# A change to a kernel

A Trainium2 kernel in raw Bass. Each change is traced through the code before it is run; then its result is given, and at the end why.

## The inputs

From the reference program:

~~~python
D_MODEL = 1024
BATCH = 1
SEQ = 512
DEPTH = 2
N_A_LAYERS = DEPTH // 2
N_B_LAYERS = DEPTH - N_A_LAYERS
HEAD_DIM = 64
RWKV_HEADS = D_MODEL // HEAD_DIM
DECAY_LORA = 64
AAA_LORA = 64
GATE_LORA = 160
ATTN_HEADS = D_MODEL // HEAD_DIM
KV_HEADS = 4
GROUP = ATTN_HEADS // KV_HEADS
WINDOW = 128
BLOCK = 128
D_FF = 2816
CONV_WIDTH = 3
RMS_EPS = 1e-6
GN_EPS = 64e-5
NEG_INF = -1e30
CHUNK = 64
Q_BLOCK = 128
N_BUCKETS = 32
MAX_DISTANCE = 128
A_HEADS = 4
A_HEAD_DIM = 64
A_V_DIM = 2 * A_HEAD_DIM
A_WIDTH = A_HEADS * A_V_DIM
B_HEADS = 8
B_HEAD_DIM = 64
B_WIDTH = B_HEADS * B_HEAD_DIM
IDX_HEADS = 8
IDX_DIM = 64
TOPK_MAX = 256
BIAS_HEADS = A_HEADS + B_HEADS
L0_WIDTH = A_WIDTH + B_WIDTH
L0_SIZES = (A_HEADS * 2 * A_HEAD_DIM, A_HEADS * 2 * A_HEAD_DIM, A_WIDTH,
            B_WIDTH, B_HEAD_DIM, B_HEAD_DIM,
            IDX_HEADS * IDX_DIM, IDX_DIM, IDX_HEADS,
            L0_WIDTH)
L0_COLS = sum(L0_SIZES)
C_HEADS = 16
C_NOPE = 64
C_ROPE = 32
C_V = 64
def setup_inputs(seed=0):
    out = dict(first_inputs(seed))
    for name, value in second_inputs(seed + 1).items():
        if name != "x":
            out[name + "_2"] = value
    return out
def setup_inputs(seed=0):
    import zlib
    import numpy as np
    out = dict(_drawn_inputs(seed))
    spreads = {}
    factors = {'w_decay1': 8.0,
     'w_decay2': 8.0,
     'sinks': 8.0,
     'conv_b': 3.357,
     'rel_bias_2': 3.871,
     'e_norm_2': 8.0,
     'e_lam_q1_2': 8.0,
     'e_lam_k1_2': 8.0,
     'e_lam_q2_2': 8.0,
     'e_lam_k2_2': 8.0,
     'e_subln_2': 8.0,
     'o_norm_2': 8.0,
     'o_q_norm_2': 8.0,
     'o_kv_norm_2': 8.0,
     'final_norm_2': 2.829}
    for name, (base, spread) in spreads.items():
        noise = np.random.default_rng([zlib.crc32(name.encode()), seed]).standard_normal(out[name].shape)
        drawn = base * np.exp(spread * noise) if base else spread * noise
        out[name] = __import__('jax').numpy.asarray(drawn.astype(out[name].dtype))
    for name, factor in factors.items():
        out[name] = (out[name] * factor).astype(out[name].dtype)
    return out
~~~

## The kernel

This version passes the check below. Parts that the changes do not touch are left out, as marked.

~~~python
from contextlib import ExitStack
import numpy as np
import concourse.bass as bass
from concourse import mybir
F32 = mybir.dt.float32
I32 = mybir.dt.int32
ALU = mybir.AluOpType
ACT = mybir.ActivationFunctionType
AX = mybir.AxisListType
P = 128
T = 512
D = 1024
KT = D // P
DFF = 2816
FT = DFF // P
HD = 64
CH = 64
NC = T // CH
PAIRS = D // (2 * HD)
QB = T // P
TOPK = min(256, T // 4)
# ... lines 22 to 74 left out
    at, n = {}, 0
    for name, a in parts.items():
        at[name] = (n, a.shape[1])
        n += a.shape[1]
    return at, np.concatenate([np.asarray(a, np.float32) for a in parts.values()], 1)
# ... lines 80 to 101 left out
LO, HI = slice(0, T // 2), slice(T // 2, T)
class Steps:
    def __init__(self, sem, names):
        self.sem, self.names, self.next = sem, names, 0
        self.index = {n: i for i, n in enumerate(names)}
        assert len(self.index) == len(names)
    def at(self, turn, name):
        return turn * len(self.names) + (self.index[name] + 1)
    def done(self, instruction, name):
        assert self.names[self.next % len(self.names)] == name, (self.names[self.next % len(self.names)], name)
        self.next += 1
        instruction.then_inc(self.sem, 1)
class Counts:
    def __init__(self, sem, turns):
        self.sem, self.next = sem, 0
        self.steps = [(turn, n) for turn, names in enumerate(turns) for n in names]
        self.value = {x: i + 1 for i, x in enumerate(self.steps)}
    def at(self, turn, name):
        return self.value[turn, name]
    def done(self, instruction, name):
        assert self.steps[self.next][1] == name, (self.steps[self.next], name)
        self.next += 1
        instruction.then_inc(self.sem, 1)
class Turns:
    def __init__(self, sem, names, before=0):
        self.sem, self.names, self.before, self.next = sem, names, before, 0
    def at(self, layer, i, s, name):
        n = len(self.names)
        return i * (2 * n) + ((layer * SEVENS + s + self.before) * n + self.names.index(name) + 1)
    def done(self, instruction, name):
        assert self.names[self.next % len(self.names)] == name, name
        self.next += 1
        instruction.then_inc(self.sem, 1)
class Kernel:
    def __init__(self, nc, ctx, ins, out):
        self.nc, self.ins, self.out, self.ctx = nc, ins, out, ctx
        self.arena = ctx.enter_context(nc.sbuf_tensor("arena", [P, ARENA], F32))
        self.ps = ctx.enter_context(nc.psum_tensor("banks", [P, 8, T], F32))
# ... lines 140 to 145 left out
    def sem(self, name):
        return self.ctx.enter_context(self.nc.semaphore(name))
    def at(self, off, *shape):
        n = int(np.prod(shape))
        assert off + n <= ARENA, (off, shape)
        v = self.arena[:, off:off + n]
        return v if len(shape) == 1 else v.rearrange(
            "p (a b) -> p a b", a=shape[0]) if len(shape) == 2 else v.rearrange(
            "p (a b c) -> p a b c", a=shape[0], b=shape[1])
# ... lines 155 to 157 left out
    def der(self, col, n=1):
        return self.arena[:, DER0 + col:DER0 + col + n] if isinstance(col, int) \
            else self.arena[:, bass.ds(col + DER0, n)]
# ... lines 161 to 210 left out
class TimeMix:
# ... lines 212 to 233 left out
        at = k.at
# ... lines 235 to 238 left out
        self.factor, self.var = at(SM0, QB), at(SM0 + QB, QB)
# ... lines 240 to 260 left out
        k, ps, V, S = self.k, self.k.ps, self.start_dve, self.start_pe
# ... lines 262 to 265 left out
        pe.wait_ge(V.sem, V.at(0, "r3"))
# ... lines 267 to 276 left out
        k, ps, V = self.k, self.k.ps, self.start_dve
# ... lines 278 to 292 left out
        k, A, V = self.k, self.start_act, self.start_dve
# ... lines 294 to 301 left out
        ps, S = self.k.ps, self.start_pe
# ... lines 303 to 306 left out
        ps, S = self.k.ps, self.start_pe
# ... lines 308 to 311 left out
        ps, S = self.k.ps, self.start_pe
# ... lines 313 to 315 left out
        k, V, A = self.k, self.start_dve, self.start_act
        def own(name):
            dve.wait_ge(V.sem, V.at(0, name))
# ... lines 319 to 326 left out
        for name, mix, cols in (("mu_w", 1, slice(0, HD)), ("mu_a", 4, slice(HD, P))):
# ... lines 328 to 330 left out
        dve.wait_ge(A.sem, A.at(0, "root"))
        V.done(dve.tensor_scalar(v, k.ps[:, 6, 0:QB], 1.0 / D, RMS_EPS, ALU.mult, ALU.add), "var")
# ... lines 333 to 352 left out
        for name, mix, out in (("k", 2, self.xk), ("g", 5, self.xg), ("r", 0, self.xr), ("v", 3, self.xv)):
# ... lines 354 to 368 left out
    def dense_tensor(self, pe, n, first, end):
        k, ps, A = self.k, self.k.ps, self.early_act
# ... lines 371 to 380 left out
        for j in range(first, end):
# ... lines 382 to 393 left out
            elif j == 8:
# ... lines 395 to 400 left out
                if n >= 2:
                    pe.wait_ge(self.tail_dve.sem, self.tail_dve.at(n - 2, "normed"))
# ... lines 403 to 454 left out
    def turned_tensor(self, pe, n, names):
        source = {"V": "V", "B": "BC", "K": "KC"}
# ... lines 457 to 465 left out
    def opening_tensor(self, pe, n):
        ps, S, V, E, A = self.k.ps, self.level_pe, self.level_dve, self.early_dve, self.early_act
# ... lines 468 to 470 left out
        if n:
            pe.wait_ge(self.scan_dve.sem, self.scan_dve.at(n - 1, "r1"))
# ... lines 473 to 483 left out
        self.turned_tensor(pe, n, ("V", "B"))
# ... lines 485 to 498 left out
    def levels_tensor(self, pe, n, fill):
        ps, S, V, A = self.k.ps, self.level_pe, self.level_dve, self.level_act
# ... lines 501 to 507 left out
        def inverse(lv, g, i):
# ... lines 509 to 546 left out
        ps, S, V, ar, vt = self.k.ps, self.level_pe, self.level_dve, self.ar[n % 2], self.by_chunk(self.t["VT"])
        pe.wait_ge(V.sem, V.at(n, "gram_k1"))
        pe.wait_ge(self.turned_act.sem, self.turned_act.at(n, "V"))
# ... lines 550 to 563 left out
        ps, S, V, A, L = self.k.ps, self.scan_pe, self.scan_dve, self.scan_act, self.level_dve
# ... lines 565 to 570 left out
        def at(c):
            return slice(c * CH, c * CH + CH)
# ... lines 573 to 627 left out
    def out_tensor(self, pe):
# ... lines 629 to 632 left out
        if t == 0:
            if m % 2 == 0:
                pe.wait_ge(k.landed[m // 2], 16 * (TURN["w_o"] + 1))
            if m < 2:
                pe.wait_ge(self.level_dve.sem, self.level_dve.at(PAIRS - 1, f"gram_k{m}"))
            if m == 3:
                pe.wait_ge(self.tail_dve.sem, self.tail_dve.at(PAIRS - 2, "normed"))
        pe.wait_ge(self.tail_dve.sem, self.tail_dve.at(t, "gated"))
        o = (m % 2 * KT + t) * P
        ins = pe.matmul(k.ps[:, self.OUT_BANK[m], :], k.ring[m // 2][:, o:o + P], k.h[:, t, :], start=t == 0, stop=False)
# ... lines 643 to 696 left out
    def early_scalar(self, act, n, names):
        k, ps, t = self.k, self.k.ps, self.t
        A, D_, V, S = self.early_act, self.dense_pe, self.early_dve, self.side_pe
        def since(steps, n, name):
            if n >= 0:
                act.wait_ge(steps.sem, steps.at(n, name))
# ... lines 703 to 748 left out
        w, bank = {"turned": (0, 5), "rhs": (1, 7)}[name]
# ... lines 750 to 755 left out
    def y_scalar(self, act, n):
        A, V = self.tail_act, self.tail_dve
        act.wait_ge(self.scan_pe.sem, self.scan_pe.at(n, "y"))
        if n:
            act.wait_ge(V.sem, V.at(n - 1, "normed"))
        A.done(act.activation(self.t["Y"], self.k.ps[:, 7, :], ACT.Copy), "y")
        A.done(act.activation(self.t["YSQ"], self.k.ps[:, 7, :], ACT.Square), "y_square")
    def y_root_scalar(self, act, n):
        act.wait_ge(self.tail_pe.sem, self.tail_pe.at(n, "var"))
# ... lines 765 to 771 left out
        S, A, c = self.level_pe, self.level_act, slice(4 * g, 4 * g + 4)
# ... lines 773 to 777 left out
        V, A, c = self.level_dve, self.level_act, slice(4 * g, 4 * g + 4)
# ... lines 779 to 829 left out
    def early_vector(self, dve, n, names):
        k, ps, t, A, V, S = self.k, self.k.ps, self.t, self.early_act, self.early_dve, self.side_pe
        by_chunk, ar = self.by_chunk, self.ar[n % 2]
        r, v = self.key_root, self.key_var
        def own(name):
            dve.wait_ge(V.sem, V.at(n, name))
        def ready(name):
            dve.wait_ge(A.sem, A.at(n, name))
        def since(steps, n, name):
            if n >= 0:
                dve.wait_ge(steps.sem, steps.at(n, name))
# ... lines 841 to 894 left out
        k, ps, S, V = self.k, self.k.ps, self.level_pe, self.level_dve
        def own(name):
            dve.wait_ge(V.sem, V.at(n, name))
# ... lines 898 to 905 left out
        V.done(dve.tensor_tensor(self.t[f"BON{n % 2}"], ps[:, 3, :], self.t["V"], ALU.mult), "bonus")
# ... lines 907 to 920 left out
        k, ps, S, V = self.k, self.k.ps, self.level_pe, self.level_dve
# ... lines 922 to 943 left out
        ps, S, V, ar = self.k.ps, self.scan_pe, self.scan_dve, self.ar[n % 2]
# ... lines 945 to 959 left out
        k, ps, t, V = self.k, self.k.ps, self.t, self.tail_dve
        r, v = self.y_root, self.y_var
        def own(name):
            dve.wait_ge(V.sem, V.at(n, name))
# ... lines 964 to 1025 left out
def stream(sp, k, name, first=0, end=None):
    slabs, width = STREAM[name]
    def slab(i, s, source):
        sp.wait_ge(k.used[s], i + TURN[name])
        sp.dma_start(k.ring[s][:, 0:width], source).then_inc(k.landed[s], 16)
    if end is None:
        with sp.Fori(0, slabs // 2) as i:
            for s in range(2):
                slab(i, s, k.ins[name][bass.ds(2 * i + s, 1), :, :].rearrange("a p n -> p (a n)"))
    else:
        for j in range(first, end):
            slab(j // 2, j % 2, k.ins[name][j, :, :])
TILES = {"w_o": 4, "o_attn": 4, "e_in": 26, "e_o": 8, "o_in": 24, "o_o": 8}
BASE = {}
_n = 0
# ... lines 1041 to 1047 stand in the diff
        self.summed, self.copied = k.sem("tile_summed"), k.sem("tile_copied")
    def start(self, act):
        act.drain().then_inc(self.copied, 4)
    def slab(self, pe, name, i, s, source, tiles=2, kt=KT, ready=None):
        k, base = self.k, BASE[name]
        pe.wait_ge(k.landed[s], i * 16 + (TURN[name] + 1) * 16)
        for m in range(tiles):
            j = (s * tiles + m) % 4
            pe.wait_ge(self.copied, i * (2 * tiles) + (base + s * tiles + m + 1))
            for t in range(kt):
                if ready and m == 0:
                    ready(t)
                ins = pe.matmul(k.ps[:, j, :], k.ring[s][:, (m * kt + t) * P:(m * kt + t + 1) * P],
                                source[:, t, :], start=t == 0, stop=t == kt - 1)
# ... lines 1062 to 1073 stand in the diff
                                start=i == 0, stop=i == KT - 1)
                if i == 0 and m == 0:
                    k.begun(ins, 0)
                if i == KT - 1:
                    ins.then_inc(self.summed, 1)
    def tensor_begun(self, pe, mix):
        k, name = self.k, "w_o"
        assert not mix.out_left
        pe.wait_ge(mix.tail_dve.sem, mix.tail_dve.at(PAIRS - 1, "gated"))
# ... lines 1083 to 1090 left out
    def tensor_halves(self, pe, name, source, bridge, n, loaded=None):
# ... lines 1092 to 1115 left out
    def landed_tensor(self, pe, name, n):
        pe.wait_ge(self.k.landed[n % 2], 16 * (TURN[name] + n // 2 + 1))
        return self.k.ring[n % 2], n % 2
    def free_tensor(self, pe, name, j):
        pe.wait_ge(self.copied, BASE[name] + j + 1)
    def tile_tensor(self, pe, name, j, ring, m, slot, ready=None, fill=None):
# ... lines 1122 to 1200 left out
class Down:
    ORDER = [1, 0, 3, 2, 5, 4, 7, 6]
    def __init__(self, k, up):
# ... lines 1204 to 1207 left out
        self.products, self.parts, self.weights, self.joined = (
            Counts(k.sem(f"down_{n}"), 2 * [x, x, x, y]) for n, x, y in zip(("products", "parts", "weights", "joined"), names, last))
# ... lines 1210 to 1216 left out
    def tensor(self, pe, layer, bridge, n):
        k, ps, up = self.k, self.k.ps, self.up
        S, A, W, J = self.products, self.parts, self.weights, self.joined
        name, actv = f"down{layer}", self.actv
        gated, crossed = 2 + layer * FT, layer * FT * 2
        last = FT // 2 - 1
        def product(n, bank, w, x, first, waits=None, after=None):
            for t in range(FT // 2):
                if waits:
                    waits(t)
                ins = pe.matmul(ps[:, bank, LO], w[:, t, :], x[:, t, :], start=first and t == 0, stop=t == last,
                                skip_group_check=not first)
                if after:
                    after(ins, t)
            S.done(ins, n)
# ... lines 1232 to 1234 left out
        for q in range(4):
            turn = 4 * layer + q
            one, two = self.raw(0, 0), self.raw(0, 1)
            def even_ready(t):
                if q == 0 and t in (0, last):
                    pe.wait_ge(up.used, gated + FT - (1 if t else 3))
            def odd_ready(t):
                if q == 0 and t in (0, last):
                    pe.wait_ge(up.used, gated + FT - (0 if t else 2))
# ... lines 1244 to 1288 left out
    def part_scalar(self, act, turn, name):
        product, bank, until = {"p1": ("P1", 0, "c11"), "u2": ("P6", 0, "c12"), "p5": ("P5", 1, "c22"), "u3": ("P7", 0, "c22")}[name]
        S, A, J = self.products, self.parts, self.joined
        act.wait_ge(S.sem, S.at(turn, product))
# ... lines 1293 to 1318 left out
    def weights_vector(self, dve, layer, q):
        k, S, W, turn = self.k, self.products, self.weights, 4 * layer + q
        a11, a12, a21, a22 = (self.raw(row, odd) for row in range(2) for odd in range(2))
        for slot in range(2):
            dve.wait_ge(k.landed[slot], (TURN[f"down{layer}"] + q + 1) * 16)
        for name, x, y, op, own, use in (("S1", a21, a22, ALU.add, None, "P5"), ("S2", self.s["S1"], a11, ALU.subtract, "S1", "P6"),
                                         ("S3", a11, a21, ALU.subtract, None, "P7"),
                                         ("S4", a12, self.s["S2"], ALU.subtract, "S2", "P3")):
# ... lines 1327 to 1332 left out
        ps, S, A, J, o = self.k.ps, self.products, self.parts, self.joined, bridge.o[n]
# ... lines 1334 to 1351 left out
    def late_vector(self, dve, layer, bridge, n, name):
        ps, S, J, o, turn = self.k.ps, self.products, self.joined, bridge.o[n], 4 * layer + 3
        if name == "P5":
            dve.wait_ge(S.sem, S.at(turn, "P5"))
# ... lines 1356 to 1403 left out
class Bridge:
    def __init__(self, k, lin, down):
        self.k, self.lin, self.down = k, lin, down
# ... lines 1407 to 1409 left out
        self.root = k.at(NSQ0 + 4 * T, 32)
# ... lines 1411 to 1436 left out
        bank, blocks = self.banks(n, norm)[0], self.blocks(norm)
# ... lines 1438 to 1445 left out
        bank, blocks = self.banks(n, norm)[1], self.blocks(norm)
# ... lines 1447 to 1465 left out
    def half_tile_scalar(self, act, n, h, i):
        ps, half = self.k.ps, (LO, HI)[h]
        act.wait_ge(self.half_summed, 4 * n + 4 * h + i + 1)
        self.half_scalar(act, n, h, i, ps[:, i, half])
        act.activation(self.o[n][:, 4 + i, half], ps[:, i, half], ACT.Copy).then_inc(self.half_copied, 1)
# ... lines 1471 to 1479 left out
        k, lin, D_ = self.k, self.lin, self.dve
# ... lines 1481 to 1528 left out
    def own(self, dve, n, name):
        dve.wait_ge(self.dve.sem, self.dve.at(0, f"{n}.{name}"))
    def inverse_vector(self, dve, n, norm):
        (r, v), b = self.factors(norm), self.blocks(norm)
        dve.wait_ge(self.act.sem, self.act.at(0, f"{n}.root{norm}"))
# ... lines 1534 to 1572 left out
        k, lin = self.k, self.lin
# ... lines 1574 to 1623 left out
class ConvUp:
    def __init__(self, k):
        self.k = k
        self.products = Turns(k.sem("up_products"), ["P1", "P5", "P6", "P3", "P7", "P2", "P4"])
# ... lines 1628 to 1637 left out
        self.summed, self.last_tap, self.taps, self.gelu, self.used = (
            k.sem(n) for n in ("up_summed", "up_last_tap", "up_taps", "up_gelu", "up_gated"))
# ... lines 1640 to 1647 left out
    def slab(self, pe, layer, pair, source, ready=None):
        k, name, base, s = self.k, f"up{layer}", layer * FT, pair % 2
        pe.wait_ge(k.landed[s], (TURN[name] + pair // 2 + 1) * 16)
# ... lines 1651 to 1661 left out
    def tensor(self, pe, layer, bridge, n):
# ... lines 1663 to 1665 left out
        self.slab(pe, layer, 2, k.h, ready=lambda t: bridge.wait_normed(pe, n, t))
# ... lines 1667 to 1675 left out
    def seven_tensor(self, pe, layer, i, s, first=False):
        k, ps, S, A, J, W = self.k, self.k.ps, self.products, self.parts, self.joined, self.weights
        a11, a12, _, a22 = self.raw(s)
        y, xa, xb = ps[:, UP + 2 * s, LO], ps[:, UP + 2 * s + 1, LO], ps[:, UP + 2 * s + 1, HI]
        def product(name, out, w, x, start):
            for q in range(4):
                ins = pe.matmul(out, w[:, q, :], x[:, q, :], start=start and q == 0, stop=q == 3, skip_group_check=not start)
                if name == "P1" and q == 0:
                    k.begun(ins, s)
            S.done(ins, name)
# ... lines 1686 to 1725 left out
    def part_scalar(self, act, layer, i, s, name):
        A, S = self.parts, self.products
        product, bank = {"p1": ("P1", 0), "p5": ("P5", 1), "u2": ("P6", 0), "u3": ("P7", 0), "c21": ("P4", 0)}[name]
        act.wait_ge(S.sem, S.at(layer, i, s, product))
# ... lines 1730 to 1734 left out
        J, A = self.joined, self.parts
# ... lines 1736 to 1821 left out
    def turned_vector(self, dve, layer, bridge, n):
        h = self.k.h
        b11, b12, b21, b22 = (h[:, odd::2, half] for odd in range(2) for half in (LO, HI))
        bridge.own(dve, n, f"h{KT - 1}")
        dve.wait_ge(self.summed, 2 * PLAIN * layer + 4)
        t1, t2, t3, t4 = self.t
        dve.tensor_tensor(t1, b12, b11, ALU.subtract).then_inc(self.turned, 1)
        dve.wait_ge(self.turned, 4 * layer + 1)
        dve.tensor_tensor(t2, b22, t1, ALU.subtract).then_inc(self.turned, 1)
        dve.tensor_tensor(t3, b22, b12, ALU.subtract).then_inc(self.turned, 1)
        dve.wait_ge(self.turned, 4 * layer + 2)
        dve.tensor_tensor(t4, b21, t2, ALU.subtract).then_inc(self.turned, 1)
    def cross_vector(self, dve, layer, q):
# ... lines 1835 to 1837 left out
        t2, t3, t4 = (tile(a, q) for a in self.cross)
        count = q * 4 + layer * FT * 2
        dve.wait_ge(self.used, q * 2 + (2 + layer * FT + 2))
        dve.tensor_tensor(t3, odd[:, HI], even[:, HI], ALU.subtract).then_inc(self.crossed, 1)
        dve.tensor_tensor(even[:, HI], even[:, HI], even[:, LO], ALU.subtract).then_inc(self.crossed, 1)
        dve.wait_ge(self.crossed, count + 2)
        dve.tensor_tensor(t2, odd[:, HI], even[:, HI], ALU.subtract).then_inc(self.crossed, 1)
        dve.wait_ge(self.crossed, count + 3)
        dve.tensor_tensor(t4, odd[:, LO], t2, ALU.subtract).then_inc(self.crossed, 1)
    def weights_vector(self, dve, layer, i, s, first=False):
        k, S, W = self.k, self.products, self.weights
        a11, a12, a21, a22 = self.raw(s % 2)
        dve.wait_ge(k.landed[s % 2], i * 16 + (TURN[f"up{layer}"] + (PLAIN + s) // 2 + 1) * 16)
        for name, x, y, op, own, use in (("S1", a21, a22, ALU.add, None, "P5"), ("S2", self.s["S1"], a11, ALU.subtract, "S1", "P6"),
                                         ("S4", a12, self.s["S2"], ALU.subtract, "S2", "P3"),
                                         ("S3", a11, a21, ALU.subtract, None, "P7")):
# ... lines 1854 to 1859 left out
        ps, S, A, J, p = self.k.ps, self.products, self.parts, self.joined, self.part
        bank = UP + 2 * s + 1
# ... lines 1862 to 1920 left out
class Attend:
# ... lines 1922 to 1925 left out
        self.scored, self.turned, self.summed = (Steps(k.sem(f"{name}_{e}"), ["x"]) for e in ("scored", "turned", "summed"))
# ... lines 1927 to 1974 left out
        for g, bank, heads in self.units(c):
# ... lines 1976 to 2006 left out
    def tensor(self, pe, ready, project, free, more=None):
# ... lines 2008 to 2018 left out
        for g, bank, heads in self.units(c):
# ... lines 2020 to 2044 left out
    def masks_vector(self, dve, c, sinks=None):
        part, n, b = self.couples[c]
        scale = -(96 ** -0.5) if part.latent else -1.0
        for w in range(2):
            raw = self.raw(c, w)
            wide = raw.shape[1]
            source = self.k.ps[:, w, 0:wide]
# ... lines 2052 to 2060 left out
            if second is not None:
                self.added.done(dve.tensor_tensor(raw, source, first, ALU.add), "x")
                dve.wait_ge(self.added.sem, self.added.at(self.add[c] + w, "x"))
                source, first = raw, second
# ... lines 2065 to 2088 left out
class Queries:
    def __init__(self, k, name, turn, pairs):
        self.k, self.turn, self.pairs = k, turn, pairs
        self.summed, self.copied = Steps(k.sem(f"{name}_queries_summed"), ["x"]), Steps(k.sem(f"{name}_queries_copied"), ["x"])
# ... lines 2093 to 2111 left out
    def ready_tensor(self, pe, n):
        pe.wait_ge(self.copied.sem, self.copied.at(n, "x"))
# ... lines 2114 to 2121 left out
class Window:
# ... lines 2123 to 2175 left out
    def kv_scalar(self, act, bridge):
# ... lines 2177 to 2185 left out
        for b in range(QB):
            act.activation(self.vt[:, b, :], k.ps[:, 2 + b // 2, (b % 2) * 256:(b % 2) * 256 + 256], ACT.Copy,
                           scale=r[:, b:b + 1]).then_inc(self.kv_act, 1)
    def tensor(self, pe, bridge, lin):
        Q, A = self.queries, self.attend
        def free(c, n):
            if n:
                pe.wait_ge(self.out.sem, self.out.at(n - 1, "x"))
        def between(s):
# ... lines 2195 to 2201 stand in the diff
        A.tensor(pe, lambda s, n: Q.ready_tensor(pe, n), between, free)
        between(None)
    def scalar(self, act):
        Q, A = self.queries, self.attend
        def more(s):
            Q.step_scalar(act, s, A)
# ... lines 2208 to 2217 left out
class Sevens:
# ... lines 2219 to 2222 left out
    def __init__(self, k, lin):
        self.k, self.lin = k, lin
# ... lines 2225 to 2229 left out
        self.products = Steps(k.sem("seven_products"), ["P1", "P5", "P6", "P3", "P7", "P2", "P4"])
# ... lines 2231 to 2234 left out
        self.turned = Steps(k.sem("seven_turned"), ["t1", "t2", "t3", "t4"])
        self.grouped = Steps(k.sem("seven_grouped"), [f"{t}_{i}" for i in range(4) for t in ("t1", "t2", "t3", "t4")])
        self.gates = [n for n in self.stage if n.endswith("in")]
        self.streams = [n for n in self.stage if n.endswith("_o")]
# ... lines 2239 to 2248 left out
    def input_blocks(x):
        return [x[:, odd::2, half] for odd in range(2) for half in (LO, HI)]
    def weight_blocks(self, slab):
        ring = self.k.ring[slab % 2][:, 0:16 * P].rearrange("p (m t c) -> p m t c", m=2, t=KT)
        return [ring[:, m, odd::2, :] for m in range(2) for odd in range(2)]
# ... lines 2254 to 2260 stand in the diff
        _, slot = lin.landed_tensor(pe, name, slab)
        lin.free_tensor(pe, name, j + 1)
        a11, a12, _, a22 = self.weight_blocks(slab)
        b11, _, b21, b22 = self.input_blocks(x)
        (t1, t2, t3, t4), s = self.t(name), self.s(name)
        y, xa, xb = self.sums(j)
# ... lines 2267 to 2278 stand in the diff
        pe.wait_ge(A.sem, A.at(n, "p1"))
        pe.wait_ge(W.sem, W.at(n, "S2"))
        pe.wait_ge(V.sem, V.at(stage, "t2" if whole else "t2_3"))
        product("P6", y, s["S2"], t2, False)
        pe.wait_ge(A.sem, A.at(n, "p5"))
        pe.wait_ge(W.sem, W.at(n, "S4"))
        product("P3", xa, s["S4"], b22, False)
        pe.wait_ge(A.sem, A.at(n, "u2"))
        pe.wait_ge(W.sem, W.at(n, "S3"))
        pe.wait_ge(V.sem, V.at(stage, "t3" if whole else "t3_3"))
# ... lines 2289 to 2291 left out
        pe.wait_ge(V.sem, V.at(stage, "t4" if whole else "t4_3"))
        product("P4", y, a22, t4, False)
    def part_scalar(self, act, name, p, j, part):
        product, bank = {"p1": ("P1", 0), "p5": ("P5", 1), "u2": ("P6", 0), "u3": ("P7", 0)}[part]
        act.wait_ge(self.products.sem, self.products.at(self.first[name] + p, product))
        self.parts.done(act.activation(self.part(name, p)[part], self.k.ps[:, j % 4 + bank, LO], ACT.Copy), part)
    def gate_scalar(self, act, name, p, j, dst, step):
        J, n = self.joined, self.turn_of(self.gates, name, p)
        if step == "c21":
            act.wait_ge(self.products.sem, self.products.at(self.first[name] + p, "P4"))
# ... lines 2302 to 2308 left out
    def turned_vector(self, dve, name, x):
        b11, b12, b21, b22 = self.input_blocks(x)
        t1, t2, t3, t4 = self.t(name)
        V, n = self.turned, self.gates.index(name)
        V.done(dve.tensor_tensor(t1, b12, b11, ALU.subtract), "t1")
        dve.wait_ge(V.sem, V.at(n, "t1"))
        V.done(dve.tensor_tensor(t2, b22, t1, ALU.subtract), "t2")
        V.done(dve.tensor_tensor(t3, b22, b12, ALU.subtract), "t3")
# ... lines 2317 to 2340 stand in the diff
        S, W, n, s = self.products, self.weights, self.first[name] + p, self.s(name)
        a11, a12, a21, a22 = self.weight_blocks(slab)
        x, y, op, own, use = {"S1": (a21, a22, ALU.add, None, "P5"), "S2": (s["S1"], a11, ALU.subtract, "S1", "P6"),
                              "S4": (a12, s["S2"], ALU.subtract, "S2", "P3"), "S3": (a11, a21, ALU.subtract, None, "P7")}[which]
        if which == "S1":
            dve.wait_ge(self.k.landed[slab % 2], 16 * (TURN[name] + slab // 2 + 1))
# ... lines 2347 to 2390 left out
class Second:
    def __init__(self, k, lin, bridge):
# ... lines 2393 to 2410 left out
        self.lat_act = Steps(k.sem("latent_norm_squared"), [f"square{t}" for t in range(5)] + ["root"])
        self.lat_dve = Steps(k.sem("latent_norm_inverse"), ["add1", "add2", "add4", "var0", "var1", "inverse", "r0", "r1", "r2", "r3",
# ... lines 2413 to 2416 left out
        self.even = Attend(k, "even", [
            Part("diff", 4, lambda n, w, b: self.queries.q[n % 2][w * HD:w * HD + HD, b * P:b * P + P],
                 lambda n, w, k0, k1: self.kg[w * HD:w * HD + HD, n, k0:k1],
                 lambda n, w, kb: self.va[:, kb, n * P:n * P + P], lambda n, w, b, wide: (self.bias[:, n, T - wide:T], None)),
            Part("sparse", 4, lambda n, w, b: self.queries.q[n % 2][w * HD:w * HD + HD, b * P:b * P + P],
                 lambda n, w, k0, k1: self.kg[w * HD:w * HD + HD, 4, k0:k1], lambda n, w, kb: self.vw[:, kb, 0:HD],
# ... lines 2423 to 2431 stand in the diff
        self.odd = Attend(k, "odd", [Part(
            "latent", PAIRS, lambda n, w, b: self.qt[n % 2 * 2 + w][:, b * P:b * P + P],
            lambda n, w, k0, k1: self.kt[n % 2 * 2 + w][:, k0:k1],
# ... lines 2435 to 2494 left out
    def even_in_scalar(self, act):
        lin, name = self.lin, "e_in"
        act.wait_ge(lin.copied, 4 + BASE[name] + 4)
        for b in range(QB):
            act.wait_ge(lin.summed, BASE[name] + 4 + b + 1)
            act.activation(self.vw[:, b, :], self.k.ps[:, b, 0:72], ACT.Copy)
            act.activation(self.va[:, b, 0:VALUES - 72], self.k.ps[:, b, 72:VALUES], ACT.Copy).then_inc(lin.copied, 1)
# ... lines 2502 to 2559 left out
    def setup_tensor(self, pe):
# ... lines 2561 to 2565 left out
        pe.matmul(k.ps[:, 5, 0:2], self.ones, k.der(44, 2), start=True, stop=True).then_inc(self.setup_pe, 1)
    def setup_scalar(self, act):
# ... lines 2568 to 2573 left out
        act.activation(k.der(40, 2), k.ps[:, 5, 0:2], ACT.Exp).then_inc(self.setup_act, 1)
# ... lines 2575 to 2583 left out
    def setup_vector(self, dve):
        k = self.k
        dve.tensor_tensor(k.der(44, 2), k.vec("lam", 0, 2), k.vec("lam", 2, 2), ALU.mult).then_inc(self.setup_dve, 1)
        dve.tensor_scalar(k.der(43), k.vec("subln"), 1.0 - LAM_INIT, None, ALU.mult)
        dve.wait_ge(self.setup_act, 2)
        dve.tensor_tensor(k.der(42), k.der(41), k.der(40), ALU.subtract).then_inc(self.setup_dve, 1)
# ... lines 2590 to 2596 left out
    def choose_vector(self, dve, part, parts):
        steps = [(i, b) for i in range(TOPK // 8) for b in range(1, QB)]
# ... lines 2599 to 2612 left out
        if part == parts - 1:
            dve.wait_ge(self.taken, len(steps) + 1)
            for b in range(1, QB):
                wide = self.idx[:, b, 0:(b + 1) * P]
                dve.tensor_scalar(wide, wide, 0.5 * TAKEN, MASKED, ALU.is_gt, ALU.mult)
    def even_tensor(self, pe):
        k, Q, A = self.k, self.queries, self.even
        def free(c, n):
# ... lines 2621 to 2626 stand in the diff
            n = s // 4 - 1
            if s % 4 == 3 and 0 <= n < 4:
                pe.wait_ge(self.norm_act.sem, self.norm_act.at(0, f"square{n}"))
# ... lines 2630 to 2634 left out
            if s % 2 == 0 and 0 <= n < 4:
                pe.wait_ge(self.norm_dve.sem, self.norm_dve.at(0, f"normed{n - 1}" if n else "r3"))
                r = self.factors()[0]
                for b in range(QB):
                    ins = pe.matmul(k.ps[:, 5, b * P:b * P + P], r[:, n * QB + b:n * QB + b + 1].broadcast_to([P, P]),
                                    self.ident, start=True, stop=True)
# ... lines 2641 to 2657 stand in the diff
    def even_scalar(self, act):
        k, Q, A = self.k, self.queries, self.even
        def more(s):
            Q.step_scalar(act, s, A)
# ... lines 2662 to 2668 stand in the diff
            if s == 20:
                act.wait_ge(self.norm_pe.sem, self.norm_pe.at(0, "sum3"))
                self.norm_act.done(act.activation(self.factors()[0], k.ps[:, 5, 0:16], ACT.Sqrt, bias=k.eps, scale=1.0 / P), "root")
        Q.scalar(act, 0, A)
        A.scalar(act, more)
    def even_vector(self, dve):
        k, A, V = self.k, self.even, self.norm_dve
        def own(name):
            dve.wait_ge(V.sem, V.at(0, name))
        def step(ins, j):
            V.done(ins, f"r{j}")
            own(f"r{j}")
        def more(s):
# ... lines 2682 to 2687 stand in the diff
            if s == 21:
                r, v = self.factors()
                dve.wait_ge(self.norm_act.sem, self.norm_act.at(0, "root"))
                V.done(dve.tensor_scalar(v, k.ps[:, 5, 0:16], 1.0 / P, RMS_EPS, ALU.mult, ALU.add), "var")
                V.done(dve.reciprocal(r, r), "inverse")
                own("inverse")
                refined(dve, v, r, step)
# ... lines 2695 to 2710 stand in the diff
        k, lin, name = self.k, self.lin, "o_in"
        lin.tensor_after(pe, name, self.bridge, 4)
        ring, slot = lin.landed_tensor(pe, name, 2)
        for j in (4, 5):
            lin.tile_tensor(pe, name, j, ring, j % 2, slot,
                            ready=(lambda t: self.bridge.wait_normed(pe, 4, t)) if j == 4 else None)
# ... lines 2717 to 2723 left out
        pe.wait_ge(self.lat_dve.sem, self.lat_dve.at(0, "normed"))
# ... lines 2725 to 2741 left out
    def latent_spread_tensor(self, pe):
        k, V = self.k, self.lat_dve
        r, _ = self.factors()
        pe.wait_ge(V.sem, V.at(0, "r3"))
# ... lines 2746 to 2779 left out
    def odd_in_vector(self, dve):
        k, lin, bridge, name, V = self.k, self.lin, self.bridge, "o_in", self.lat_dve
        def own(step):
            dve.wait_ge(V.sem, V.at(0, step))
# ... lines 2784 to 2808 left out
        dve.wait_ge(self.lat_act.sem, self.lat_act.at(0, "root"))
# ... lines 2810 to 2827 left out
    def rope_vector(self, dve):
# ... lines 2829 to 2831 left out
        dve.tensor_tensor(self.rot[0][rows], self.kg[other, 5, :], trig[other], ALU.mult).then_inc(self.rope_dve, 1)
        dve.tensor_tensor(self.rot[1][rows], self.kg[rows, 5, :], trig[rows], ALU.mult).then_inc(self.rope_dve, 1)
# ... lines 2834 to 2861 left out
    def latent_tensor(self, pe):
        A = self.odd
        def ready(s, n):
            pe.wait_ge(self.odd_act.sem, self.odd_act.at(n, "k1"))
            pe.wait_ge(self.odd_dve.sem, self.odd_dve.at(n, "q1"))
        def project(s):
            n, what = (s + 5) // 4, (s + 5) % 4
            if n < PAIRS and what < 3:
                self.project_tensor(pe, n, ("q0", "q1", "k")[what])
# ... lines 2871 to 2877 stand in the diff
        for what in ("q0", "q1", "k"):
            self.project_tensor(pe, 0, what)
# ... lines 2880 to 2885 stand in the diff
            eng.wait_ge(self.odd.scored.sem, self.odd.scored.at(8 * (n - 2) + 7, "x"))
    def pair_scalar(self, act, n, what):
        k, S = self.k, self.odd_pe
# ... lines 2889 to 2911 left out
    def latent_vector(self, dve):
        A = self.odd
        def more(s):
# ... lines 2915 to 2921 left out
            if s == 26:
                dve.wait_ge(self.odd_pe.sem, self.odd_pe.at(PAIRS - 1, "k"))
                dve.wait_ge(self.odd_out.sem, self.odd_out.at(5, "x"))
# ... lines 2925 to 2949 left out
    def vector(self, dve):
# ... lines 2951 to 2958 left out
        dve.wait_ge(self.odd_out.sem, self.odd_out.at(PAIRS - 1, "x"))
# ... lines 2960 to 2963 left out
def program(nc, ins, out):
    with ExitStack() as ctx:
        k = Kernel(nc, ctx, ins, out)
        mix, lin, up, win = TimeMix(k), Linear(k), ConvUp(k), Window(k)
# ... lines 2968 to 2979 left out
        def _(sp):
# ... lines 2981 to 2987 left out
            sp.dma_start(k.arena[:, CONST0 + first:CONST0 + CR.shape[1]], ins["consts_rwkv"][:, first:]).then_inc(mix.masks_loaded, 16)
            stream(sp, k, "w_mix")
            stream(sp, k, "w_o", 0, 3)
            sp.wait_ge(mix.tail_dve.sem, mix.tail_dve.at(PAIRS - 1, "gated"))
# ... lines 2992 to 3067 left out
def laid_out(i):
# ... lines 3069 to 3086 left out
    mix = []
# ... lines 3088 to 3141 left out
~~~

## The check

Each version is built for the chip and then run in the instruction-level simulator with its race detector on. The run must end, and the outputs must be finite and agree with the reference within bounds. A version can fail by a data race, a semaphore race, a deadlock, NaN or inf, wrong values, a read of memory that it has not written, or a refusal by the build. The simulator fills memory that was never written with NaN and refuses most reads of bytes that still belong to an earlier tile.

## Change 1, to the kernel above

~~~diff
--- before.py
+++ after.py
@@ -1041,7 +1041,7 @@
 for _name, _tiles in TILES.items():
     BASE[_name] = _n
     _n += _tiles
-EARLY_PARTS = {28: (0,), 29: (1,), 30: (2,), 31: (3,), 32: (4, 5), 33: (6,), None: (7,)}
+EARLY_PARTS = {27: (0,), 28: (1,), 29: (2,), 30: (3,), 31: (4,), 32: (5,), 33: (6,), None: (7,)}
 class Linear:
     def __init__(self, k):
         self.k = k
@@ -1062,12 +1062,13 @@
                 if m == 0 and t == 0:
                     k.begun(ins, s)
             ins.then_inc(self.summed, 1)
-    def early_tensor(self, pe, name, s, order, source, ready):
+    def early_tensor(self, pe, name, s, order, source, ready, free):
         k = self.k
         for i in EARLY_PARTS.get(s, ()):
             t = order[i]
             if i == 0:
                 pe.wait_ge(k.landed[0], 16 * (TURN[name] + 1))
+                free()
             ready(t)
             for m in range(2):
                 ins = pe.matmul(k.ps[:, 6 + m, :], k.ring[0][:, (m * KT + t) * P:(m * KT + t + 1) * P], source[:, t, :],
@@ -2195,7 +2196,7 @@
             if s is not None:
                 Q.step_tensor(pe, s)
             lin.early_tensor(pe, "o_attn", s, range(KT), self.k.at(MIX0, KT, T),
-                             lambda t: pe.wait_ge(self.out.sem, self.out.at(t, "x")))
+                             lambda t: pe.wait_ge(self.out.sem, self.out.at(t, "x")), lambda: Q.ready_tensor(pe, PAIRS - 1))
         bridge.wait_normed(pe, 1, KT - 1)
         Q.tensor(pe, 0, Q.AHEAD)
         pe.wait_ge(self.kv_act, QB)
@@ -2254,7 +2255,15 @@
     def sums(self, j):
         ps = self.k.ps
         return ps[:, j % 4, LO], ps[:, j % 4 + 1, LO], ps[:, j % 4 + 1, HI]
+    def open_tensor(self, pe, name, j, slab, x):
+        self.lin.landed_tensor(pe, name, slab)
+        self.lin.free_tensor(pe, name, j + 1)
+        w, b11 = self.weight_blocks(slab)[0], self.input_blocks(x)[0]
+        for q in range(4):
+            ins = pe.matmul(self.sums(j)[0], w[:, q, :], b11[:, q, :], start=q == 0, stop=q == 3)
+        self.products.done(ins, "P1")
     def tensor(self, pe, name, p, j, slab, x):
+        opened = name in self.streams and p == 0
         k, lin, S, A, W, n = self.k, self.lin, self.products, self.parts, self.weights, self.first[name] + p
         whole = name in self.gates
         V, stage = (self.turned, self.gates.index(name)) if whole else (self.grouped, self.streams.index(name))
@@ -2267,12 +2276,13 @@
         def product(name, out, w, x, start):
             for q in range(4):
                 ins = pe.matmul(out, w[:, q, :], x[:, q, :], start=start and q == 0, stop=q == 3, skip_group_check=not start)
-                if name == "P1" and q == 0:
+                if name == ("P5" if opened else "P1") and q == 0:
                     k.begun(ins, slot)
                 if name == "P4" and q == 2:
                     ins.then_inc(lin.summed, 2)
             S.done(ins, name)
-        product("P1", y, a11, b11, True)
+        if not opened:
+            product("P1", y, a11, b11, True)
         pe.wait_ge(W.sem, W.at(n, "S1"))
         pe.wait_ge(V.sem, V.at(stage, "t1" if whole else "t1_3"))
         product("P5", xa, s["S1"], t1, True)
@@ -2317,24 +2327,26 @@
         dve.wait_ge(V.sem, V.at(n, "t2"))
         V.done(dve.tensor_tensor(t4, b21, t2, ALU.subtract), "t4")
     GROUPS = {"e_o": (0, 2, 1, 3), "o_o": (0, 1, 2, 3)}
-    def group_vector(self, dve, name, i, x):
+    def group_vector(self, dve, name, i, x, steps=(0, 1)):
         q = self.GROUPS[name][i]
         b11, b12, b21, b22 = (b[:, q, :] for b in self.input_blocks(x))
         t1, t2, t3, t4 = (t[:, q, :] for t in self.t(name))
         V, n = self.grouped, self.streams.index(name)
-        V.done(dve.tensor_tensor(t1, b12, b11, ALU.subtract), f"t1_{i}")
-        dve.wait_ge(V.sem, V.at(n, f"t1_{i}"))
-        V.done(dve.tensor_tensor(t2, b22, t1, ALU.subtract), f"t2_{i}")
-        V.done(dve.tensor_tensor(t3, b22, b12, ALU.subtract), f"t3_{i}")
-        dve.wait_ge(V.sem, V.at(n, f"t2_{i}"))
-        V.done(dve.tensor_tensor(t4, b21, t2, ALU.subtract), f"t4_{i}")
+        if 0 in steps:
+            V.done(dve.tensor_tensor(t1, b12, b11, ALU.subtract), f"t1_{i}")
+            dve.wait_ge(V.sem, V.at(n, f"t1_{i}"))
+            V.done(dve.tensor_tensor(t2, b22, t1, ALU.subtract), f"t2_{i}")
+        if 1 in steps:
+            V.done(dve.tensor_tensor(t3, b22, b12, ALU.subtract), f"t3_{i}")
+            dve.wait_ge(V.sem, V.at(n, f"t2_{i}"))
+            V.done(dve.tensor_tensor(t4, b21, t2, ALU.subtract), f"t4_{i}")
     def ahead_vector(self, dve, name, s, x):
-        if s in (26, 28, 30):
-            self.group_vector(dve, name, (s - 26) // 2, x)
-        if s == 31:
+        if 26 <= s < 32:
+            self.group_vector(dve, name, (s - 26) // 2, x, (s % 2,))
+        if s == 32:
             self.weight_vector(dve, name, 0, 1, "S1")
             self.weight_vector(dve, name, 0, 1, "S2")
-        if s == 32:
+        if s == 33:
             self.weight_vector(dve, name, 0, 1, "S4")
             self.weight_vector(dve, name, 0, 1, "S3")
     def weight_vector(self, dve, name, p, slab, which):
@@ -2423,9 +2435,9 @@
                  lambda n, w, b, wide: (self.bias[:, 2 * n + 4 + w, T - wide:T], self.idx[:, b, 0:wide]))])
         self.oc, self.osq = k.at(OC0, 4, T), k.at(OSQ0, 2, T)
         self.norm_pe = Steps(k.sem("even_norm_summed"), [f"sum{n}" for n in range(4)] + [f"spread{n}" for n in range(4)])
-        self.norm_act = Steps(k.sem("even_norm_squared"), [f"{e}{n}" for n in range(4) for e in ("copy", "square")] + ["root"])
-        self.norm_dve = Steps(k.sem("even_norm_inverse"), ["var", "inverse", "r0", "r1", "r2", "r3"]
-                              + [f"{e}{n}" for n in range(4) for e in ("normed", "gated")])
+        self.norm_act = Steps(k.sem("even_norm_squared"), [f"square{n}" for n in range(4)] + ["root"])
+        self.norm_dve = Steps(k.sem("even_norm_inverse"), [f"gated{n}" for n in range(4)] + ["var", "inverse", "r0", "r1", "r2", "r3"]
+                              + [f"normed{n}" for n in range(4)])
         self.even_out, self.odd_out = Steps(k.sem("even_out"), ["x"]), Steps(k.sem("odd_out"), ["x"])
         self.qt, self.kt = [k.at(QT0 + i * T, T) for i in range(4)], [k.at(KT0 + i * T, T) for i in range(4)]
         late = k.const(CA_AT, "late")
@@ -2621,6 +2633,7 @@
             pair = c // QB
             if 1 <= pair <= 4:
                 pe.wait_ge(self.norm_act.sem, self.norm_act.at(0, f"square{pair - 1}"))
+                pe.wait_ge(self.norm_dve.sem, self.norm_dve.at(0, f"gated{pair - 1}"))
             elif pair > 4:
                 pe.wait_ge(self.even_out.sem, self.even_out.at(pair - 5, "x"))
         def more(s):
@@ -2641,17 +2654,18 @@
                 self.norm_pe.done(ins, f"spread{n}")
         def ready(t):
             if t < 4:
-                pe.wait_ge(self.norm_dve.sem, self.norm_dve.at(0, f"gated{t}"))
+                pe.wait_ge(self.norm_dve.sem, self.norm_dve.at(0, f"normed{t}"))
             else:
                 pe.wait_ge(self.even_out.sem, self.even_out.at(t - 4, "x"))
         def between(s):
             if s is not None:
                 Q.step_tensor(pe, s)
-            self.lin.early_tensor(pe, "e_o", s, (4, 0, 5, 1, 2, 3, 6, 7), self.mix, ready)
+            self.lin.early_tensor(pe, "e_o", s, (4, 0, 5, 1, 2, 3, 6, 7), self.mix, ready, lambda: Q.ready_tensor(pe, PAIRS - 1))
         pe.wait_ge(self.index_act.sem, self.index_act.at(23, "x"))
         Q.tensor(pe, 0, Q.AHEAD)
         pe.wait_ge(self.lin.copied, 4 + BASE["e_in"] + 26)
         A.tensor(pe, lambda s, n: Q.ready_tensor(pe, s // QB), between, free, more)
+        self.sevens.open_tensor(pe, "e_o", 2, 1, self.mix)
         between(None)
     def factors(self):
         return self.k.at(ST0 + 32, 16), self.k.at(ST0 + 48, 16)
@@ -2662,7 +2676,6 @@
             n = s // 4 - 1
             if s % 4 == 1 and 0 <= n < 4:
                 act.wait_ge(A.summed.sem, A.summed.at(4 * n + 3, "x"))
-                self.norm_act.done(act.activation(self.oc[:, n, :], k.ps[:, 4, :], ACT.Copy), f"copy{n}")
                 if n >= 2:
                     act.wait_ge(self.norm_pe.sem, self.norm_pe.at(0, f"sum{n - 2}"))
                 self.norm_act.done(act.activation(self.osq[:, n % 2, :], k.ps[:, 4, :], ACT.Square), f"square{n}")
@@ -2682,6 +2695,9 @@
             if s < 32 - self.EARLY:
                 self.choose_vector(dve, self.EARLY + s, 32)
             pair = s // 4 - 1
+            if s % 4 == 1 and 0 <= pair < 4:
+                dve.wait_ge(A.summed.sem, A.summed.at(4 * pair + 3, "x"))
+                V.done(dve.tensor_tensor(self.oc[:, pair, :], k.ps[:, 4, :], self.kg[:, pair + 6, :], ALU.mult), f"gated{pair}")
             if s % 4 == 1 and pair >= 4:
                 dve.wait_ge(A.summed.sem, A.summed.at(4 * pair + 3, "x"))
                 self.even_out.done(dve.tensor_tensor(self.mix[:, pair, :], k.ps[:, 4, :], self.kg[:, pair + 6, :], ALU.mult), "x")
@@ -2695,16 +2711,14 @@
             n = (s - 23) // 2
             if s % 2 == 1 and 0 <= n < 4:
                 dve.wait_ge(self.norm_pe.sem, self.norm_pe.at(0, f"spread{n}"))
-                oc = self.oc[:, n, :]
-                V.done(dve.scalar_tensor_tensor(oc, oc, k.der(43), k.ps[:, 5, :], ALU.mult, ALU.mult), f"normed{n}")
-                own(f"normed{n}")
-                V.done(dve.tensor_tensor(self.mix[:, n, :], oc, self.kg[:, n + 6, :], ALU.mult), f"gated{n}")
+                V.done(dve.scalar_tensor_tensor(self.mix[:, n, :], self.oc[:, n, :], k.der(43), k.ps[:, 5, :], ALU.mult, ALU.mult),
+                       f"normed{n}")
             if s == 26:
-                own("gated1")
+                own("normed1")
             if s == 28:
                 dve.wait_ge(self.even_out.sem, self.even_out.at(1, "x"))
             if s == 30:
-                own("gated3")
+                own("normed3")
             self.sevens.ahead_vector(dve, "e_o", s, self.mix)
         A.vector(dve, more, lam=self.lam)
     def odd_in_tensor(self, pe):
@@ -2871,7 +2885,8 @@
             out(s)
         def out(s):
             self.lin.early_tensor(pe, "o_o", s, range(KT), self.mix,
-                                  lambda t: pe.wait_ge(self.odd_out.sem, self.odd_out.at(t, "x")))
+                                  lambda t: pe.wait_ge(self.odd_out.sem, self.odd_out.at(t, "x")),
+                                  lambda: ready(None, PAIRS - 1))
         def free(c, n):
             if n:
                 pe.wait_ge(self.odd_out.sem, self.odd_out.at(n - 1, "x"))
@@ -2880,6 +2895,7 @@
         self.project_tensor(pe, 1, "q0")
         pe.wait_ge(self.lin.copied, 4 + BASE["o_in"] + 24)
         A.tensor(pe, ready, project, free)
+        self.sevens.open_tensor(pe, "o_o", 2, 1, self.mix)
         out(None)
     def free_pair(self, eng, n):
         if n >= 2:
~~~

### Trace

1. The hunks, in order.
- `EARLY_PARTS`: parts 0 to 5 move to s = 27 to 32, one each. PSUM banks 6 and 7.
- `early_tensor`: new argument `free`, called at i == 0.
- `Window.tensor`: passes `Q.ready_tensor(pe, PAIRS - 1)`.
- `Sevens.open_tensor`: new, issues "P1" into `sums(j)[0]`. `tensor` gains `opened`, skips "P1" and moves `k.begun` to "P5".
- `group_vector` is split in two halves. `ahead_vector` runs them over s = 26 to 31, and the weights at 32 and 33.
- `norm_act` loses `copy{n}`. `norm_dve` is reordered to gated, var, inverse, r, normed.
- `even_tensor`: `free` adds a wait on `gated{pair-1}`, `ready` waits on `normed{t}`, and `open_tensor(pe, "e_o", 2, 1, ...)` is added.
- `even_scalar`: the Copy of bank 4 into `oc` is removed.
- `even_vector`: a new `gated{pair}` reads bank 4 into `oc`, `normed{n}` writes `mix`, and the `own` names change.
- `latent_tensor`: `free` is `ready(None, PAIRS - 1)`, and `open_tensor` is added for "o_o".

2. Name order in `norm_dve`. `gated{pair}` fires at `s % 4 == 1` with pair = s // 4 - 1, so at s = 5, 9, 13, 17. "var" to "r3" come at s = 21, and `normed{n}` at s = 23, 25, 27, 29. This matches the new list: gated0..3 = 1..4, var = 5, r3 = 10, normed0..3 = 11..14. `norm_act` has square0..3 at s = 5 to 17 and root at s = 20, values 1..5. The asserts in `done` hold.

3. The readers of bank 4 for pairs 0 to 3. In the old code both readers were on ScalarE: the Copy, then the Square. In the new code, at s = 5, n = 0:
- ScalarE: `act.wait_ge(A.summed.sem, A.summed.at(4 * n + 3, "x"))`, value 4, then `act.activation(self.osq[:, n % 2, :], k.ps[:, 4, :], ACT.Square)`.
- VectorE: `dve.wait_ge(A.summed.sem, A.summed.at(4 * pair + 3, "x"))`, also value 4, then `dve.tensor_tensor(self.oc[:, pair, :], k.ps[:, 4, :], ...)`.

Both read all 128 partitions and 512 columns of bank 4. Does anything order one after the other?

4. ScalarE side. For n = 0 and 1 the block has no further wait. For n = 2 and 3 it adds `norm_pe` `sum{n - 2}`, which follows an earlier square and not `gated{n}`. No printed line makes ScalarE wait on `norm_dve`.

VectorE side. Its only `norm_act` wait is "root" at s = 21, after all four gated steps. The TensorE `free` waits on both `square{pair-1}` and `gated{pair-1}`, which holds back the next writer but does not order the two readers.

The bodies of `A.scalar`, `A.vector` and `Q.step_scalar` are left out. On the printed lines both engines are released by the same TensorE increment, at values 4, 8, 12 and 16.

5. Is a read against a read a fault? The Trainium skill, page "PSUM — Partial Sum Buffer", states that two different engines on one bank and quadrant at once raise a collision error, a ScalarE read with a VectorE read included, and that the readers mostly get wrong data. The kernel is raw Bass, so only written waits keep engines apart.

The passing code serialises such a pair elsewhere. At s = 21 VectorE reads `k.ps[:, 5, 0:16]` only after `dve.wait_ge(self.norm_act.sem, ... "root")`, the Sqrt that read the same columns. The new bank 4 pair has no such line. This is an unordered bank conflict, first at pair 0.

6. Reuse of bank 4 and the values. For pair 1 to 4, `free` waits on square and gated of the pair before, so TensorE does not overwrite early. The product changes from (o · der43 · spread) · gate to ((o · gate) · der43) · spread, which differs only by rounding. `osq` still squares the ungated bank. Each new VectorE instruction has one PSUM input, which is legal.

`oc[:, n]` is written at s = 4n + 5 and read at s = 23 + 2n. `own("inverse")` waits for value 6, above gated3 = 4, so that same-engine read is covered. `kg[:, pair + 6]` for pair 0 to 3 is now read from s = 5. The line that orders its writer before VectorE is left out. TensorE passes `lin.copied` at `4 + BASE["e_in"] + 26` before `A.tensor`, and VectorE waits on `A.summed`, so the chain holds for writes counted in `copied`.

7. `ahead_vector` for "e_o", groups (0, 2, 1, 3), where group q covers tiles 2q and 2q + 1.
- s = 26, 27: q = 0, tiles 0 and 1, after `own("normed1")`.
- s = 28, 29: q = 2, tiles 4 and 5, after `even_out.at(1)`, written at s = 25.
- s = 30, 31: q = 1, tiles 2 and 3, after `own("normed3")`, written at s = 29.

The second half reads the same tiles later and waits on `t2_{i}` before t4. The name order t1, t2, t3, t4 per group is kept. The weight steps need s = 33 to be reached in the VectorE loop, which is left out. `EARLY_PARTS` already used 33 on TensorE.

8. `EARLY_PARTS` against `ready`. For "e_o" the order is (4, 0, 5, 1, 2, 3, 6, 7).
- s = 27 needs tile 4, written by VectorE at s = 21.
- s = 28 needs normed0 (s = 23), and s = 29 needs tile 5 (s = 25).
- s = 30, 31, 32 need normed1, 2, 3 (s = 25, 27, 29).
- s = 33 needs tile 6 (s = 29).

Every producer is earlier. For "o_attn" and "o_o", tile 0 comes at 27 and tile 5 at 32, also behind the producers by the wait on `odd_out.at(5)` at s = 26. Banks 6 and 7 are taken one step earlier, behind the new `free()` on the last query copy. Whether that copy is issued before s = 27 is decided by left-out lines. `ready(None, 7)` does not use s.

9. `open_tensor`. With j = 2 it writes `ps[:, 2, LO]` with `start=q == 0`, after `landed_tensor` for slab 1 and `free_tensor(name, 3)`. It reads `x[:, 0::2, LO]`, tiles 0, 2, 4, 6. All were waited for by `ready` at s ≤ 33, and tile 7 is not read. "P1" is counted once, since `tensor` skips it when `opened`. The early matmuls in `between(None)` use banks 6 and 7, so bank 2's written-bits survive for "P6".

`k.begun` still fires once per slab, now on "P5". Its body is left out. Whether the attention's readers of bank 2 have finished when `A.tensor` returns is also decided by left-out lines, so this place stays open as a possible second race.

10. Weighing. Steps 2, 6 and 7 close, and steps 8 and 9 show no fault on the printed lines. Steps 3 to 5 show ScalarE and VectorE reading bank 4 with no order between them on any schedule, met at s = 5 of the even attention. The earlier change in the window attention, part 0 at s = 27, carries its own wait. The forecast is a PSUM bank conflict, reported as a data race. The remaining doubt is an ordering inside the left-out attention steps.

Verdict before the run: it fails with a data race (chance of passing: 30 in 100).

### Result

The version failed with a data race.

~~~text
PsumBankConflict: PSUM bank conflict (core 0): DVE READ(banks) and the earlier Activation READ(banks) both use PSUM bank 4, partitions 0-31, and nothing orders them: the earlier instruction is Activation instruction #1112 and engine DVE is only synchronized with Activation instructions through #1109.
Prior Instruction I-11530 : ACT Activation wait:S[even_summed]>=4 out=[dt.float32@arena_set+48350:[[52992, 128], [1, 512]]] in=[dt.float32@banks_set+2048:[[4096, 128], [1, 512]], 0, 1, 0] func=ActivationFunctionType.Square  update:S[even_norm_squared]++1
Current Instruction I-15874 : DVE TensorTensor wait:S[even_summed]>=4 out=[dt.float32@arena_set+46302:[[52992, 128], [1, 512]]] in=[dt.float32@banks_set+2048:[[4096, 128], [1, 512]], dt.float32@arena_set+31678:[[52992, 128], [1, 512]]] op=AluOpType.mult  update:S[even_norm_inverse]++1
~~~

## Trying a fix

Steps 3 to 5 found it: Activation #1112 is `square0`, the DVE TensorTensor is `gated0`, both released by `even_summed` >= 4 on bank 4, while DVE is synchronized only through #1109. One must wait; since `gated0` needs nothing past #1109, the Square is chosen.

~~~diff
--- before.py
+++ after.py
@@ -2679,4 +2679,5 @@
                 if n >= 2:
                     act.wait_ge(self.norm_pe.sem, self.norm_pe.at(0, f"sum{n - 2}"))
+                act.wait_ge(self.norm_dve.sem, self.norm_dve.at(0, f"gated{n}"))
                 self.norm_act.done(act.activation(self.osq[:, n % 2, :], k.ps[:, 4, :], ACT.Square), f"square{n}")
             if s == 20:
~~~

Each Square now starts after `gated{n}`, counts 1 to 4, and TensorE's `free` keeps the next pair behind both readers. A cycle would need `gated{n}` to depend on its own Square; for pair 0 the message speaks against that, and the later pairs likely repeat it. Remaining risk lies in faults hidden so far: the new VectorE writer of `oc`, or bank 2 under `open_tensor`. A pass is more likely than not. Chance of passing: 77 in 100.

The patched version passed the check.

The pass confirms that the added wait closes the bank 4 conflict without a deadlock or count error for any of the four pairs. The patched version was not run on a chip. The patch cures the fault and adds one order only; it gives up the overlap of the Square and the multiply, which the bank did not allow. The choice of side rested on message counts for pair 0, and its extension to later pairs on left-out lines.

## Why change 1 failed

The rule comes from the Trainium skill, "PSUM — Partial Sum Buffer": two engines may not touch one bank and quadrant at once, reads against reads included. Before the change, both readers of bank 4 for pairs 0 to 3 stood on ScalarE, so no second reading engine was involved.

On a chip, if the two reads overlap in time, that page reports a collision error and mostly wrong read data (not run).

The trace in hindsight. The forecast was right, and steps 3 to 5 decided it. Step 8 is wrong in one reason: the wait on `odd_out.at(5)` at s = 26 is a VectorE wait in `latent_vector`, so it does not by itself hold TensorE, and it says nothing of "o_attn", whose parts wait on `self.out`. What orders the early parts is the `ready` wait of each on `out.at(t)` or `odd_out.at(t)`. Step 1 is loose in one detail: part 5 already stood at s = 32, so only parts 0 to 4 move. Neither touches the forecast.

Step 4's doubt is settled by the message: the left-out attention steps do not order this pair. Steps 6, 7, 8 and 9 rested partly on left-out lines: the writer of `kg`, s = 33 on VectorE, the last query copy, `k.begun` and the readers of bank 2. The patched version keeps all of those lines unchanged and passes, so the possible second race on bank 2 in step 9 is not reported by the checker.

To carry over. When a change moves a PSUM read or write to another engine in raw Bass, list the reads and writes by other engines of the same bank and quadrant. Waiting on the same TensorE increment does not order two engines with each other. Where nothing else orders them, one must wait, directly or through other waits, on the other's completion.
